# A change to a kernel

A Trainium2 kernel in raw Bass. Each change is traced through the code before it is run; then its result is given, and at the end why.

## The inputs

From the reference program:

~~~python
D_MODEL = 1024
BATCH = 1
SEQ = 256
DEPTH = 1
HEAD_DIM = 64
N_DIFF_HEADS = D_MODEL // 2 // (2 * HEAD_DIM)
DIFF_WIDTH = N_DIFF_HEADS * 2 * HEAD_DIM
N_DIL_HEADS = D_MODEL // 2 // HEAD_DIM
DIL_WIDTH = N_DIL_HEADS * HEAD_DIM
MIX_WIDTH = DIFF_WIDTH + DIL_WIDTH
DIL_PATTERNS = ((128, 1), (512, 4), (2048, 16))
N_BUCKETS = 32
REL_MAX_DIST = 1024
Q_BLOCK = 128
N_EXPERTS = 16
EC_K = 2
D_FF = 256 * ((8 * D_MODEL // 3 + 255) // 256)
NORM_EPS = 1e-6
SUBLN_EPS = 1e-5
NEG = -1e30
DEPTH_2 = 2
GRID_W = 64
CTX_LEN = 256
N_MIXERS = 3
ROPE_THETA = 10000.0
LN_EPS = 1e-5
RMS_EPS = 1e-6
D_FF_2 = 4 * D_MODEL
MLA_HEADS = 8
MLA_Q_RANK = 512
MLA_KV_RANK = 256
MLA_NOPE = 128
MLA_ROPE = 64
MLA_V = 128
NA_HEADS = 16
NA_HEAD_DIM = D_MODEL // NA_HEADS
NA_WIN_ROWS = 8
NA_WIN_COLS = 16
GQA_HEAD_DIM = 128
GQA_Q_HEADS = D_MODEL // GQA_HEAD_DIM
GQA_KV_HEADS = GQA_Q_HEADS // 4
GQA_GROUP = GQA_Q_HEADS // GQA_KV_HEADS
_drawn_inputs = setup_inputs
def setup_inputs(seed=0):
    out = dict(first_inputs(seed))
    for name, value in second_inputs(seed + 1).items():
        if name != "x":
            out[name + "_2"] = value
    return out
def setup_inputs(seed=0):
    import zlib
    import numpy as np
    out = dict(_drawn_inputs(seed))
    spreads = {}
    factors = {'lam_q1': 3.134,
     'lam_q2': 8.0,
     'subln_g': 4.225,
     'norm2_g': 3.586,
     'norm_f_g': 2.85,
     'mla_q_norm_2': 8.0,
     'mla_kv_norm_2': 8.0,
     'na_b_qkv_2': 8.0,
     'na_rpb_2': 8.0}
    for name, (base, spread) in spreads.items():
        noise = np.random.default_rng([zlib.crc32(name.encode()), seed]).standard_normal(out[name].shape)
        drawn = base * np.exp(spread * noise) if base else spread * noise
        out[name] = __import__('jax').numpy.asarray(drawn.astype(out[name].dtype))
    for name, factor in factors.items():
        out[name] = (out[name] * factor).astype(out[name].dtype)
    return out
~~~

## The kernel

This version passes the check below. Parts that the changes do not touch are left out, as marked.

~~~python
from contextlib import ExitStack
import numpy as np
import concourse.bass as bass
from concourse import mybir
F32 = mybir.dt.float32
ALU = mybir.AluOpType
ACT = mybir.ActivationFunctionType
AX = mybir.AxisListType
P = 128
D = 1024
KC = D // P
S = 256
NT = S // P
HD = 64
DIFF_HEADS, DIL_HEADS = 4, 8
HALF_W = D // 2
N_IN = 3 * D
N_EXPERTS = 16
CAP = 2 * S // N_EXPERTS
D_FF = 2816
FCH = D_FF // P
D_FF2 = 4096
MLA_HEADS, Q_RANK, KV_RANK, NOPE, ROPE = 8, 512, 256, 128, 64
# ... lines 24 to 62 left out
class Steps:
    def __init__(self, sem, names):
        self.sem, self.names, self.done = sem, list(names), 0
    def __call__(self, name):
        assert self.names[self.done] == name, (self.names[self.done], name)
        self.done += 1
        return 1
    def at(self, name):
        return self.names.index(name) + 1
class Count:
    def __init__(self, sem):
        self.sem, self.n = sem, 0
# ... lines 75 to 78 left out
    def __init__(self, mms, evac, on, last_of=()):
        self.mms, self.evac, self.on, self.last_of = mms, evac, on, last_of
def build(nc, A):
    ctx = ExitStack()
    with nc.Block(no_gpsimd_drain=True) as block, ctx:
        def sem(name):
            return ctx.enter_context(nc.semaphore(name))
        def sb(name, shape, on=None):
            return (on or ctx).enter_context(nc.sbuf_tensor(name, [P] + list(shape), F32))
        ps = ctx.enter_context(nc.psum_tensor("ps", [P, 8, 512], F32))
# ... lines 89 to 93 left out
        small = sb("small", [64])
        zeros = sb("zeros", [P])
# ... lines 96 to 104 left out
        job_done = Count(sem("job_done"))
# ... lines 106 to 125 left out
        released = {}
# ... lines 127 to 135 left out
        class Loop:
# ... lines 137 to 146 left out
            def arrived(self, pe, m, i):
                pe.wait_ge(slot_loaded[(self.n0 + i) % SLOTS], m * (16 * len(self.srcs) // SLOTS) + arrival[self.n0 + i])
                return self.n0 + i
# ... lines 150 to 177 left out
        def feed(sp, limit=None):
            while fed[0] < len(pieces) and (limit is None or fed[0] < limit):
                n = fed[0]
                if pieces[n] is None or (n >= SLOTS and n - SLOTS not in released):
                    return
                if n >= SLOTS:
                    sp.wait_ge(*released[n - SLOTS])
# ... lines 185 to 190 left out
        def arrived(pe, n):
            pe.wait_ge(slot_loaded[n % SLOTS], arrival[n])
        class Run:
            def __init__(self, jobs, banks=(0, 1, 2, 3)):
                self.jobs, self.banks = jobs, banks
                self.base = job_done.take(len(jobs))
                self.pos, self.count = [], {"act": 0, "dve": 0}
                self.first = {"act": job_act.take(sum(j.on == "act" for j in jobs)),
                              "dve": job_dve.take(sum(j.on == "dve" for j in jobs))}
                for j in jobs:
                    self.count[j.on] += 1
                    self.pos.append(self.count[j.on])
            def out_of(self, eng, i):
                j = self.jobs[i]
                s = job_act if j.on == "act" else job_dve
                eng.wait_ge(s.sem, self.first[j.on] + self.pos[i])
            def finished(self, eng):
# ... lines 208 to 213 stand in the diff
                    if i >= len(self.banks):
                        self.out_of(pe, i - len(self.banks))
                    bank = ps[:, self.banks[i % len(self.banks)], :]
                    for k, ((rows, lo, hi), lhsT, rhs, start, stop, tr, piece) in enumerate(j.mms):
                        if each is not None:
                            each(i, k)
                        if piece is not None and piece not in seen:
                            arrived(pe, piece)
                            seen.add(piece)
                        if tr:
                            last = nc.tensor.transpose(bank[0:rows, lo:hi], lhsT, rhs)
                        else:
                            last = nc.tensor.matmul(bank[0:rows, lo:hi], lhsT, rhs, start=start, stop=stop)
                    last.then_inc(job_done.sem, 1)
                    for piece in j.last_of:
                        released[piece] = (job_done.sem, self.base + i + 1)
            def ev(self, eng, on, lo=0, hi=None):
                for i, j in list(enumerate(self.jobs))[lo:hi]:
                    if j.on == on:
                        eng.wait_ge(job_done.sem, self.base + i + 1)
                        s = job_act if on == "act" else job_dve
                        j.evac(ps[:, self.banks[i % len(self.banks)], :]).then_inc(s.sem, 1)
        class Pass(Run):
            def __init__(self, jobs, banks, per, used=None):
                super().__init__(jobs, banks)
                self.per, self.used = per, used
            def part(self, i):
                w = 512 // self.per
                return ps[:, self.banks[i // self.per], w * (i % self.per):w * (i % self.per) + w]
            def pe(self, pe, free=None, beside=None, lo=0, hi=None):
                depth = len(self.jobs[0].mms)
                for k in range(depth)[lo:hi]:
                    if beside is not None:
                        beside(k)
                    for i, j in enumerate(self.jobs):
                        if k == 0 and free is not None:
                            free(pe, i)
                        _, lhsT, rhs, _, _, _, piece = j.mms[k]
                        if i == 0:
                            arrived(pe, piece)
                        last = nc.tensor.matmul(self.part(i), lhsT, rhs, start=(k == 0 and i % self.per == 0),
                                                stop=(k == depth - 1), skip_group_check=True)
                        if k == depth - 1:
                            last.then_inc(job_done.sem, 1)
                    if self.used is not None:
                        if k < depth - 1:
                            last.then_inc(self.used, 1)
                            released[piece] = (self.used, k + 1)
                        else:
                            released[piece] = (job_done.sem, self.base + len(self.jobs))
            def ev(self, eng, on):
                for i, j in enumerate(self.jobs):
                    if j.on == on:
                        eng.wait_ge(job_done.sem, self.base + (i // self.per + 1) * self.per)
                        j.evac(self.part(i)).then_inc((job_act if on == "act" else job_dve).sem, 1)
        class Turned(Pass):
# ... lines 270 to 276 left out
            def pe_scaled(self, pe, diag):
                for c in range(KC):
# ... lines 279 to 281 left out
                    last.then_inc(job_done.sem, 1)
# ... lines 283 to 288 left out
            def pe(self, pe, normed):
                for t in range(NT):
                    normed(pe, t)
                    for c in range(KC):
                        last = nc.tensor.transpose(self.part(c)[:, t * P:t * P + P], self.y[:, t, c * P:(c + 1) * P], ident)
                        if t == NT - 1:
                            last.then_inc(job_done.sem, 1)
            def pe_together(self, pe):
                for c in range(KC):
                    for t in range(NT):
                        last = nc.tensor.transpose(self.part(c)[:, t * P:t * P + P], self.y[:, t, c * P:(c + 1) * P], ident)
                    last.then_inc(job_done.sem, 1)
        class TurnedProducts:
# ... lines 302 to 312 left out
            def pe(self, pe, rows_free):
                H, T, run_t = self.H, self.T, self.run_t
                for g in range(len(self.ids)):
                    arrived(pe, self.ids[g])
                    if g == 1:
                        rows_free(pe)
                    if g >= 4:
                        pe.wait_ge(self.combined, g - 3)
                    W, sums = self.weights(g)
                    bank = 2 * (g % 4)
                    products = [(0, 0, W["11"], H["11"]), (0, 1, W["12"], H["21"]), (1, 2, W["22"], T[4]), (0, 3, sums[3], T[3]),
                                (1, 0, sums[1], T[1]), (0, 2, sums[2], T[2]), (1, 1, sums[4], H["22"])]
                    turned = {4: 1, 3: 2, 5: 3, 2: 4}
                    for n in (0, 1, 6, 4, 3, 5, 2) if g == 0 else range(7):
                        b, at, lhs, rhs = products[n]
                        if g == 0 and n < 2:
                            for c in range(4 * n, 4 * n + 4):
                                run_t.out_of(pe, c)
                        if g == 0 and n in turned:
                            pe.wait_ge(self.turned_sums, turned[n])
                        if n == 3:
                            pe.wait_ge(self.weight_sums, 2 * g + 1)
                        if n == 6:
                            pe.wait_ge(self.weight_sums, 2 * g + 2)
                        for k in range(4):
                            last = nc.tensor.matmul(ps[:, bank + b, at * P:at * P + P], lhs[:, k, :], rhs[:, k, :],
                                                    start=(k == 0), stop=(k == 3), skip_group_check=True)
                    last.then_inc(self.done, 1)
                    released[self.ids[g]] = (self.done, g + 1)
# ... lines 342 to 357 left out
            def turn_sums(self, dve):
                H, T, run_t = self.H, self.T, self.run_t
# ... lines 360 to 412 left out
        def transposes(n, src, dst, scale=None, bias=None):
            jobs = []
            for c in range(n):
                mms = [((P, t * P, t * P + P), src(t, c), ident, True, True, True, None) for t in range(NT)]
                ev, on = turn(c, dst(c), scale and scale(c), bias and bias(c), S)
                jobs.append(Job(mms, ev, on))
            return jobs
        def vc(i):
            return vcol[:, i:i + 1]
        class Attention:
# ... lines 423 to 430 left out
            def finished(self, eng):
                eng.wait_ge(out_done.sem, self.b["o"] + len(self.units))
            def pe(self, pe):
                for _ in self.pe_units(pe):
                    pass
            def pe_units(self, pe):
# ... lines 437 to 454 left out
                def times_values(u):
                    nt, nk = self.units[u]["nt"], 4 // self.units[u]["nt"]
                    pe.wait_ge(probT_sb.sem, self.b["ts"] + u + 1)
                    if u >= 1:
                        pe.wait_ge(out_done.sem, self.b["o"] + u)
                    for t in range(nt):
                        for c in range(nk):
                            col = (c * nt + t) * P
                            v = self.units[u]["v"](c)
                            o = 256 * (u % 2) + t * P
                            last = nc.tensor.matmul(ps[:, self.bank + 3, o:o + v.shape[1]], self.probsT[:, u % 2, col:col + P],
                                                    v, start=(c == 0), stop=(c == nk - 1))
                    last.then_inc(pv_done.sem, 1)
# ... lines 468 to 498 left out
            def dve_units(self, dve, own, tally):
# ... lines 500 to 507 left out
                def results(u):
# ... lines 509 to 511 left out
                    for t in range(unit["nt"]):
# ... lines 513 to 515 left out
                        if unit.get("minus") is not None:
# ... lines 517 to 522 left out
                for u, unit in enumerate(self.units):
# ... lines 524 to 538 left out
                    if unit.get("minus") is not None:
# ... lines 540 to 546 left out
        class PairAttention:
            PROBS, TURNS = 3, 3
            def __init__(self, name, units, pairs, probs, probsT, evac):
                self.units, self.pairs, self.probs, self.probsT, self.evac = units, pairs, probs, probsT, evac
                self.per = len(units) // len(pairs)
                self.scored, self.top, self.exped, self.inverse, self.scaled, self.turned, self.copied, self.valued, self.out = \
                    (sem(f"{name}_{n}") for n in ("scored", "top", "exp", "inverse", "scaled", "turned", "copied",
                                                  "valued", "out"))
            def finished(self, eng):
                eng.wait_ge(self.out, len(self.pairs))
# ... lines 557 to 563 stand in the diff
                        pe.wait_ge(self.top, 2 * (u - 1))
                    for b, lo, hi, lhsT, rhs, start, stop in self.units[u]["scores"]:
                        last = nc.tensor.matmul(ps[:, 2 * (u % 2) + b, lo:hi], lhsT, rhs, start=start, stop=stop,
                                                skip_group_check=True)
                    last.then_inc(self.scored, 1)
                def turn_over(u):
                    for b in range(2):
                        i = 2 * u + b
                        pe.wait_ge(self.scaled, i + 1)
                        if i >= self.TURNS:
                            pe.wait_ge(self.copied, i - self.TURNS + 1)
                        for c in range(4):
                            last = nc.tensor.transpose(ps[:, 4 + i % self.TURNS, c * P:c * P + P],
                                                       self.probs[:, u % self.PROBS, b, c * P:c * P + P], ident)
                        last.then_inc(self.turned, 1)
                def times_values(j):
                    pe.wait_ge(self.copied, 2 * self.per * (j + 1))
                    if j >= 1:
                        pe.wait_ge(self.out, j)
                    for out, lhsT, rhs, start, stop in self.pairs[j]["values"](ps[:, 7, 256 * (j % 2):256 * (j % 2) + S],
# ... lines 584 to 598 stand in the diff
                j, t = divmod(u, self.per)
                if j >= 2:
                    act.wait_ge(self.valued, j - 1)
                src = ps[:, 4 + i % self.TURNS, :].rearrange("p (c q) -> p c q", c=4)
                dst = self.probsT[j % 2][:, b, :, t * P:t * P + P]
                return nc.scalar.activation(dst, src, ACT.Identity)
            def act(self, act):
                for u in range(len(self.units) + 1):
# ... lines 607 to 614 left out
                    if u >= 1:
                        for b in range(2):
                            self.copy(act, u - 1, b).then_inc(self.copied, 1)
            def dve(self, dve):
# ... lines 619 to 635 left out
                self.result(dve, len(self.pairs) - 1)
# ... lines 637 to 639 left out
        class HeadPairs:
            PROBS, TURNS = 3, 2
            def __init__(self, name, units, values, out, probs, probsT):
                self.units, self.values, self.out_tile, self.probs, self.probsT = units, values, out, probs, probsT
                self.pairs = len(units) // NT
                self.scored, self.top, self.exped, self.inverse, self.scaled, self.turned, self.copied, self.valued, self.out = \
                    (sem(f"{name}_{n}") for n in ("scored", "top", "exp", "inverse", "scaled", "turned", "copied",
                                                  "valued", "out"))
            def finished(self, eng):
                eng.wait_ge(self.out, self.pairs)
# ... lines 650 to 655 stand in the diff
                    if u >= 2:
                        pe.wait_ge(self.exped, 2 * (u - 1))
                    for b, lo, hi, lhsT, rhs, start, stop in self.units[u]:
                        last = nc.tensor.matmul(ps[:, 2 * (u % 2) + b, lo:hi], lhsT, rhs, start=start, stop=stop,
                                                skip_group_check=True)
                    last.then_inc(self.scored, 1)
                def turn_over(u):
                    for b in range(2):
                        i = 2 * u + b
                        pe.wait_ge(self.scaled, i + 1)
                        if i >= self.TURNS:
                            pe.wait_ge(self.copied, i - self.TURNS + 1)
# ... lines 668 to 671 left out
                def times_values(j):
                    pe.wait_ge(self.copied, 2 * NT * (j + 1))
                    if j >= 2:
                        pe.wait_ge(self.out, j - 1)
                    for b in range(2):
                        for c in range(4):
                            last = nc.tensor.matmul(ps[:, 6 + j % 2, S * b:S * b + S], self.values(2 * j + b, c),
                                                    self.probsT[j % 2][:, b, c, :], start=(c == 0), stop=(c == 3),
                                                    skip_group_check=True)
                    last.then_inc(self.valued, 1)
                scores(0)
                scores(1)
                for u in range(n):
                    turn_over(u)
                    if u >= NT and u % NT == 0:
# ... lines 687 to 693 stand in the diff
                        for b in range(2):
                            act.wait_ge(self.top, 2 * u + b + 1)
                            if u >= self.PROBS:
# ... lines 697 to 702 left out
                    if u >= 1:
                        j, t = divmod(u - 1, NT)
                        for b in range(2):
# ... lines 706 to 709 left out
                            nc.scalar.activation(self.probsT[j % 2][:, b, :, t * P:t * P + P],
                                                 ps[:, 4 + i % self.TURNS, :].rearrange("p (c q) -> p c q", c=4),
                                                 ACT.Identity).then_inc(self.copied, 1)
            def dve(self, dve):
# ... lines 714 to 733 left out
                result(self.pairs - 1)
        class FirstAttention:
            def __init__(self, units, probs, probsT, fill):
                self.units, self.probs, self.probsT, self.fill = units, probs, probsT, fill
                self.scored, self.top, self.exped, self.inverse, self.scaled, self.turned, self.copied, self.valued, self.out = \
                    (sem(f"a1_{n}") for n in ("scored", "top", "exp", "inverse", "scaled", "turned", "copied", "valued", "out"))
# ... lines 740 to 744 left out
            def finished(self, eng):
                eng.wait_ge(self.out, len(self.units))
# ... lines 747 to 749 left out
            def pe(self, pe):
                def scores(u):
# ... lines 752 to 754 left out
                    for t in range(NT):
                        for b in range(2):
                            rows = slice(HD * b, HD * b + HD)
# ... lines 758 to 760 left out
                def turn_over(u):
                    for b, i in enumerate(self.turns[u]):
                        pe.wait_ge(self.scaled, 4 * u + (4 if len(self.turns[u]) == 1 else 2 * b + 2))
                        if i >= 2:
                            pe.wait_ge(self.copied, i - 1)
# ... lines 766 to 771 left out
                def times_values(u):
                    pe.wait_ge(self.copied, self.turns[u][-1] + 1)
                    if u >= 2:
                        pe.wait_ge(self.out, u - 1)
                    for out, lhsT, rhs, start, stop in self.units[u]["values"](ps[:, 4 + u % 2, 0:S], self.probsT[u % 2]):
                        last = nc.tensor.matmul(out, lhsT, rhs, start=start, stop=stop, skip_group_check=True)
                    last.then_inc(self.valued, 1)
# ... lines 779 to 789 left out
            def act(self, act, between):
                n = len(self.units)
                for u in range(n + 1):
# ... lines 793 to 801 left out
                    if u >= 1:
                        for b, i in enumerate(self.turns[u - 1]):
# ... lines 804 to 806 left out
                            nc.scalar.activation(self.probsT[(u - 1) % 2][:, b, :, :].rearrange("p c q -> p (c q)"),
                                                 ps[:, 2 + i % 2, :], ACT.Identity).then_inc(self.copied, 1)
# ... lines 809 to 893 left out
        def ln_names():
            return [f"ln_{n}{t}" for t in range(NT) for n in ("var", "done")]
# ... lines 896 to 920 left out
        def ln_act(act, acts, dves, which=""):
            act.wait_ge(dves.sem, dves.at("ln_var" + which))
            nc.scalar.activation(small[:, 42:44], small[:, 40:42], ACT.Sqrt).then_inc(acts.sem, acts("ln_sd" + which))
# ... lines 924 to 930 left out
        def ada_piece(pe, layer, i, base, bank0, first=0, last_k=KC - 1):
# ... lines 932 to 939 left out
            released[n] = (ada_done.sem, base + i + 1)
        def ada_jobs(layer, half, rows):
            jobs = []
            for b in range(2):
                chunk = 24 * half + 12 * b
                mms = [((P, P * c, P * c + P), rows[:, b, P * c:P * c + P], ident, True, True, True, None) for c in range(3)]
                def ev(bank, chunk=chunk):
                    src = bank[:, 0:ADA_W].rearrange("p (c j s) -> p j c s", c=3, j=4)[:, :, :, 0:2]
                    dst = modc[:, layer, chunk:chunk + 12, :].rearrange("p (j c) s -> p j c s", c=3)
                    add = vcol[:, V_ADA + 48 * layer + chunk:V_ADA + 48 * layer + chunk + 12]\
                        .rearrange("p (j c o) -> p j c o", c=3, o=1).to_broadcast([P, 4, 3, 2])
                    return nc.vector.tensor_tensor(dst, src, add, ALU.add)
# ... lines 952 to 959 left out
        def plan_square(w, rows=3):
            where = {}
# ... lines 962 to 990 left out
        early = ExitStack()
# ... lines 992 to 1003 left out
        a1 = Steps(sem("p1_act"), ["sq0", "sd", "h1", "silu", "lam"])
        v1 = Steps(sem("p1_dve"), ["zeros", "var", "inv", "h0", "cols", "lamsum", "scp"])
# ... lines 1006 to 1013 left out
        run_v = Run(cjobs[0:1])
# ... lines 1015 to 1017 left out
        def projections():
            jobs = []
            cols = [0, 512, 1536, 2048]
            for n in range(16):
                lo = cols[n // 4] + (n % 4) * P
                mms = [((P, 0, S), slot(id_in[k], N_IN)[:, lo:lo + P], hT[:, k, :], k == 0, k == KC - 1, False, id_in[k])
# ... lines 1024 to 1027 left out
        def value_jobs():
            jobs = []
            for n, lo in enumerate((1024, 2560)):
                for t in range(NT):
                    mms = [((P, 0, 512), hT[:, k, t * P:(t + 1) * P], slot(id_in[k], N_IN)[:, lo:lo + 512],
# ... lines 1033 to 1041 left out
        def _(pe):
# ... lines 1043 to 1053 left out
            def free(pe, i):
                run_p.out_of(pe, 2 * i)
                run_p.out_of(pe, 2 * i + 1)
            def beside(k):
# ... lines 1058 to 1080 left out
        def _(act):
# ... lines 1082 to 1084 left out
            rows = [("ada_b_2", V_ADA, 96), ("norm1_g", V_N1, 8), ("norm2_g", V_N2, 8), ("c_2", V_C, 8),
# ... lines 1086 to 1097 left out
            act.wait_ge(v1.sem, v1.at("zeros"))
# ... lines 1099 to 1102 left out
            nc.scalar.activation(small[:, 0:NT], small[:, 0:NT], ACT.Sqrt).then_inc(a1.sem, a1("sd"))
            act.wait_ge(v1.sem, v1.at("inv"))
            nc.scalar.activation(h[:, 1, :], x[:, 1, :], ACT.Identity, scale=small[:, 1:2]).then_inc(a1.sem, a1("h1"))
# ... lines 1106 to 1118 left out
        def _(dve):
            nc.vector.memset(zeros[:, :], 0.0).then_inc(v1.sem, v1("zeros"))
# ... lines 1121 to 1154 left out
        units = []
# ... lines 1156 to 1210 left out
        def moe_piece(e, i):
# ... lines 1212 to 1216 left out
            rows = down_d[bass.ds(e * D_FF, D_FF), :].rearrange("(p c) f -> p c f", p=P)
# ... lines 1218 to 1242 left out
        LEAD, PAIRS = 6, GROUPS // 4
# ... lines 1244 to 1273 left out
        pairs = Loop(pair_srcs, PAIRS)
# ... lines 1275 to 1278 left out
        ids_x = {}
# ... lines 1280 to 1290 left out
        id_nao = plan_square(A["na_w_o_2"].rearrange("l (k p) f -> p (l k) f", p=P), 2)
# ... lines 1292 to 1295 left out
        GATES = ((0, 2), (0, 5), (1, 2), (1, 5))
        def store_gate(eng, n):
            layer, which = GATES[n]
# ... lines 1299 to 1329 left out
        def out_jobs():
            jobs = []
            for t in range(NT):
                for half in range(2):
                    mms = [((P, 0, 512), hT[:, k, t * P:(t + 1) * P], sq_at(id_out, k, 512 * half, 512 * half + 512),
# ... lines 1335 to 1339 left out
        def turned_jobs():
            jobs = []
            for t in range(NT):
                for b in range(2):
                    mms = [((P, c * P, c * P + P), h[:, t, (4 * b + c) * P:(4 * b + c + 1) * P], ident, True, True, True, None)
                           for c in range(4)]
                    dst = hT[:, 4 * b:4 * b + 4, t * P:(t + 1) * P]
                    def ev(bank, b=b, dst=dst):
                        src = bank.rearrange("p (c s) -> p c s", c=4)
                        return nc.vector.tensor_copy(dst, src) if b else nc.scalar.activation(dst, src, ACT.Identity)
# ... lines 1350 to 1550 left out
        def modulated(layer, which, s, dst, off=0):
# ... lines 1552 to 1554 left out
        def gate_jobs(layer, which, s, gB, on=None):
            jobs = []
            for half in range(2):
                mms = [((P, c * P, c * P + P), mod(layer, which, 4 * half + c, s).to_broadcast([P, P]), ident,
# ... lines 1559 to 1570 left out
        def square_jobs(oT, where, s, gB):
            jobs = []
            for t in range(NT):
                for half in range(2):
                    mms = [((P, 0, 512), oT[:, k, t * P:(t + 1) * P], sq_at(where, k, 512 * half, 512 * half + 512),
                            k == 0, k == KC - 1, False, where[k][0]) for k in range(KC)]
                    part = streams[s][:, t, 512 * half:512 * half + 512]
                    gate = gB[:, 512 * half:512 * half + 512]
                    jobs.append(Job(mms, lambda bank, part=part, gate=gate: gated(bank, part, gate), "dve",
                                    sorted({n for n, _ in where.values()}) if (t, half) == (1, 1) else ()))
            return jobs
        class LatentAttention:
            def __init__(self, s, ids, buf, banks):
                self.s, self.buf = s, buf
                name = f"mla{s}"
                hT, qT, cq, ckv, kpe, cqT, ckvT, qpe, qpeT = (buf[k] for k in
# ... lines 1587 to 1591 left out
                for t in range(NT):
                    mms = [((P, 0, Q_RANK), hT[:, k, t * P:(t + 1) * P],
# ... lines 1594 to 1598 left out
                for t in range(NT):
                    mms = [((P, 0, w), hT[:, k, t * P:(t + 1) * P], slot(ids["dkv"][0], KC * w)[:, k * w:(k + 1) * w],
# ... lines 1601 to 1623 left out
                for t in range(NT):
                    mms = [((P, 0, 512), cqT[:, k, t * P:(t + 1) * P], uq(k, 0, 0), k == 0, k == 3, False,
# ... lines 1626 to 1628 left out
                for hh in range(MLA_HEADS):
                    mms = [((P, 0, S), uq(k, hh * (NOPE + ROPE), NOPE), cqT[:, k, :], k == 0, k == 3, False,
# ... lines 1631 to 1640 left out
                for hh in range(MLA_HEADS):
                    mms = [((P, 0, S), slot(ids["ukv"][k], 2 * D)[:, 256 * hh:256 * hh + P], ckvT[:, k, :], k == 0, k == 1,
# ... lines 1643 to 1645 left out
                for t in range(NT):
                    for half in range(2):
                        def wv(k, half=half):
                            return slot(ids["ukv"][k], 2 * D).rearrange("p (h f) -> p h f", f=256)[:, 4 * half:4 * half + 4, P:256]
                        mms = [((P, 0, 512), ckvT[:, k, t * P:(t + 1) * P], wv(k), k == 0, k == 1, False, ids["ukv"][k])
# ... lines 1651 to 1655 left out
                self.a = Steps(sem(f"{name}_act"), rms_names(4) if s else ["sq0", "sq1", "sd_q", "sq2", "sq3", "sd_kv"])
                self.v = Steps(sem(f"{name}_dve"), ["var", "norms"] if s else ["var_q", "norm_q", "var_kv", "norms", "rope_q"])
                if s == 0:
                    units = []
                    for j in range(MLA_HEADS // 2):
                        for t in range(NT):
# ... lines 1662 to 1666 left out
                            for n, rot in enumerate((kpeTc, kpeT)):
                                for b in range(2):
                                    rows = slice(HD * b, HD * b + HD)
# ... lines 1670 to 1745 left out
            def tokens_act(self, act):
# ... lines 1747 to 1753 left out
                def root(i, after, name):
                    act.wait_ge(v.sem, v.at(after))
                    nc.scalar.activation(small[:, i:i + 2], small[:, i:i + 2], ACT.Sqrt).then_inc(a.sem, a(name))
# ... lines 1757 to 1832 left out
        buf = {"hT": hT, "qT": sb("c_qT", [KC, S], ex), "qpe": sb("c_qpe", [NT, 512], ex), "qpeT": sb("c_qpeT", [4, S], ex)}
# ... lines 1834 to 1843 left out
        gB = view(buf["qpe"], 1, D)[:, 0, :]
        m_relu, m_h1 = view(buf["qT"], 4, 512)[:, 0:2, :], view(buf["qT"], 4, 512)[:, 2:4, :]
        CB = (4, 5, 6, 7)
        run_ada1 = Run(ada_jobs(1, 0, rows0[:, 0:2, :]), (6, 7))
        lat = LatentAttention(1, ids_c, buf, CB)
# ... lines 1849 to 1859 left out
        def ctx_w(name, k, lo, n):
            piece = slot(ids_c[name + str(k // 2)], 2 * D)
            return piece[:, (k % 2) * D + lo:(k % 2) * D + lo + n]
        jobs = []
        for n in range(KC):
            mms = [((P, 0, S), ctx_w("nk", k, n * P, P), buf["hT"][:, k, :], k == 0, k == KC - 1, False, ids_c[f"nk{k // 2}"])
# ... lines 1866 to 1869 left out
        jobs = []
        for t in range(NT):
            for half in range(2):
                mms = [((P, 0, 512), buf["hT"][:, k, t * P:(t + 1) * P], ctx_w("nv", k, 512 * half, 512), k == 0, k == KC - 1,
                        False, ids_c[f"nv{k // 2}"]) for k in range(KC)]
                def ev(bank, t=t, half=half):
                    part = slice(512 * half, 512 * half + 512)
                    return nc.vector.tensor_tensor(cx[:, t, part], bank, vbc[:, part], ALU.add)
                jobs.append(Job(mms, ev, "dve"))
        run_nv = Pass(jobs, CB, 1, nv_used)
        ca = Steps(sem("ctx_act"), ["ln_sd", "ln_sd2"])
        cv = Steps(sem("ctx_dve"), ["ln_var", "ln_done", "ln_var2", "ln_done2"])
# ... lines 1882 to 1953 left out
        def expert_act(act, e, beside=None):
# ... lines 1955 to 1958 left out
            nc.scalar.activation(hgT[:, 0:512], ps[:, 3, :], ACT.Identity, scale=0.5).then_inc(e_trA, 1)
# ... lines 1960 to 1962 left out
            nc.scalar.activation(ye[:, 0:512], ps[:, UP, :], ACT.Identity).then_inc(e_yA, 1)
        def expert_dve(dve, e, beside=None):
# ... lines 1965 to 1985 left out
        def _(pe):
# ... lines 1987 to 2049 left out
            def straight(e):
                def piece(i):
# ... lines 2052 to 2062 left out
            with pe.Fori(0, PAIRS) as m:
                for d in range(2):
                    def piece(i):
# ... lines 2066 to 2119 left out
        def _(act):
            nc.scalar.activation(small[:, 63:64], zeros[:, 0:1], ACT.Identity).then_inc(e_sc, 1)
# ... lines 2122 to 2158 left out
            act.dma_start(kc_dram, buf["qT"][:, :, :].rearrange("p k s -> p (k s)")).then_inc(kc_stored, 16)
            expert_act(act, FINAL)
        @block.vector
        def _(dve):
# ... lines 2163 to 2206 left out
            for t in range(NT):
                for half in range(2):
                    last = gated(ps[:, CB[2 * t + half], :], cx[:, t, 512 * half:512 * half + 512],
                                 gB[:, 512 * half:512 * half + 512])
# ... lines 2211 to 2222 left out
        gB = sb("gB", [D], second)
# ... lines 2224 to 2227 left out
        af, vf = Steps(sem("pf_act"), ["sq0", "sd"]), Steps(sem("pf_dve"), ["var", "diag"])
# ... lines 2229 to 2231 left out
        def _(act):
            nc.scalar.activation(small[:, 60:61], zeros[:, 0:1], ACT.Sqrt)
            act.wait_ge(e_add, 2 * N_EXPERTS + 1)
            nc.scalar.activation(gB[:, :], x[:, 0, :], ACT.Square, accum_out=inv_f[:, 0:1]).then_inc(af.sem, af("sq0"))
# ... lines 2236 to 2239 left out
            nc.scalar.activation(inv_f, inv_f, ACT.Sqrt).then_inc(af.sem, af("sd"))
# ... lines 2241 to 2244 left out
        def _(dve):
# ... lines 2246 to 2251 left out
            nc.vector.tensor_scalar(inv_f, inv_f, 1.0 / D, 1e-6, ALU.mult, ALU.add).then_inc(vf.sem, vf("var"))
            dve.wait_ge(af.sem, af.at("sd"))
            link(dve, nc.vector.reciprocal(inv_f, inv_f))
# ... lines 2255 to 2276 stand in the diff
            def _(sp):
                feed(sp)
            @block.scalar
            def _(act):
                att.finished(act)
# ... lines 2282 to 2290 stand in the diff
                    beside.act(act)
# ... lines 2292 to 2302 stand in the diff
                    for half in range(2):
                        i = 2 * t + half
                        run_w.ev(dve, "dve", i, i + 1)
                        run_w.out_of(dve, i)
# ... lines 2307 to 2309 left out
            def banks_free(eng):
                run_w.finished(eng)
            def normed(eng, t):
                eng.wait_ge(v.sem, v.at(f"ln_done{t}"))
            return banks_free, normed
        def mlp(name, layer, s, ids, banks_free, input_normed, prefetch=None, beside=None, tail=None, finish=None, mixed=None):
# ... lines 2316 to 2323 left out
            run_t = Turned(x, lambda c: hT[:, c, :], lambda c: fold[:, 0, c:c + 1], lambda c: fold[:, 1, c:c + 1],
                           (2, 3, 4, 5) if beside else (0, 1, 2, 3))
            a, v = Steps(sem(f"{name}_act"), ["ln_sd0", "ln_sd1"]), Steps(sem(f"{name}_dve"), ["gain"] + ln_names())
# ... lines 2327 to 2334 left out
            H = {"11": hT[:, upper, here], "12": hT[:, upper, there], "21": hT[:, lower, here], "22": hT[:, lower, there]}
            T = {i + 1: tokens[:, i, :, :] for i in range(4)}
# ... lines 2337 to 2372 left out
            def _(pe):
                if beside:
# ... lines 2375 to 2377 left out
                    pe.wait_ge(beside.rows_out, 1)
                else:
                    run_t.pe(pe, input_normed)
                def first(g):
# ... lines 2382 to 2413 left out
                    released[ids[1, g]] = (first_done.sem, fb + g + 1)
# ... lines 2415 to 2431 left out
                for g in range(FAST):
# ... lines 2433 to 2435 left out
                    if g < FAST - 1:
# ... lines 2437 to 2443 left out
                        released[ids[2, g]] = (mlp_used.sem, used + g + 1)
                    else:
# ... lines 2446 to 2448 left out
                        released[ids[2, g]] = (products_done.sem, pb + 7)
# ... lines 2450 to 2462 left out
                for g in range(FAST, GROUPS):
                    released[ids[2, g]] = (mlp_used.sem, used + FAST - 1 + 3)
# ... lines 2465 to 2595 left out
            def normed(eng, t):
                eng.wait_ge(v.sem, v.at(f"ln_done{t}"))
            return normed
        st = ExitStack()
        buf = {k: sb(f"x_{k}", shape, st) for k, shape in
               {"hT": [KC, S], "qT": [MLA_HEADS, S], "work": [3 * D], "ckv": [NT, KV_RANK + ROPE], "kpe": [NT, 2 * ROPE],
                "ckvT": [2, S], "qpeT": [4, S], "kT": [KC, S], "kpeT": [S], "va": [NT, D]}.items()}
        for i, (k, n) in enumerate((("cq", NT), ("cqT", 4), ("qpe", NT))):
            buf[k] = buf["work"][:, D * i:D * (i + 1)].rearrange("p (a b) -> p a b", a=n)
        lat = LatentAttention(0, ids_x, buf, (0, 1, 2, 3))
# ... lines 2606 to 2608 left out
        def _(pe):
            pe.wait_ge(vf.sem, vf.at("diag"))
            lat.tokens_pe(pe)
            lat.run_q.finished(pe)
            lat.att.pe(pe)
# ... lines 2614 to 2620 left out
        def _(act):
            lat.tokens_act(act)
            load_gate(act, 0, gB)
            lat.att.act(act)
        @block.vector
        def _(dve):
            lat.tokens_dve(dve)
            lat.att.dve(dve)
        class SecondHalf:
            def __init__(self):
                self.rows = ada_rows
# ... lines 2632 to 2638 left out
            def dve_rest(self, dve):
                dve.wait_ge(ada_done.sem, ada1_base + 2 * KC)
                dve.wait_ge(self.rows_out, 1)
                for b in range(2):
                    row = self.rows[:, b, :]
                    last = nc.vector.tensor_tensor(row, ps[:, 2 + b, 0:ADA_W], row, ALU.add)
                last.then_inc(self.rows_out, 1)
            def act(self, act):
                act.wait_ge(ada_done.sem, ada1_base + SPLIT)
# ... lines 2648 to 2655 stand in the diff
        window_loaded = sem("na_window_loaded")
        def load_window(act):
            act.wait_ge(rpb_stored, 16)
            for half in range(2):
# ... lines 2660 to 2665 left out
        class BiasTables:
            def __init__(self):
                self.cleared, self.ready = sem("na_zeros"), sem("na_tables")
            def pool(self, pool):
                banks_free(pool)
# ... lines 2671 to 2683 left out
        normed = mlp("mlp_x", 0, 0, mlp_x, banks_free, normed, load_window, second_half, tables, mixed=lat.att)
# ... lines 2685 to 2692 left out
        qT = kTc
        vb = gB
# ... lines 2695 to 2697 left out
        na_gain = sem("na_gain")
# ... lines 2699 to 2714 left out
        jobs = []
        for t in range(NT, 2 * NT):
            for half in range(2):
                mms = [((P, 0, 512), hT2[:, k, t * P:(t + 1) * P],
                        slot(id_nv[k // 2], 2 * D)[:, (k % 2) * D + 512 * half:(k % 2) * D + 512 * half + 512],
                        k == 0, k == KC - 1, False, id_nv[k // 2]) for k in range(KC)]
                def ev(bank, t=t, half=half):
                    return nc.vector.tensor_tensor(va(t)[:, 512 * half:512 * half + 512], bank,
                                                   vb[:, 512 * half:512 * half + 512], ALU.add)
                jobs.append(Job(mms, ev, "dve", id_nv if (t, half) == (3, 1) else ()))
        run_v = Run(jobs, (0, 1, 2, 3))
        run_a = Run(ada_jobs(1, 1, ada_rows), (4, 5))
        @block.tensor
        def _(pe):
# ... lines 2729 to 2731 left out
            run_qk.pe(pe, lambda pe: pe.wait_ge(second_half.rows_out, 2))
            pe.wait_ge(run_qk.combined, 6)
            run_v.pe(pe)
            pe.wait_ge(run_qk.combined, 7)
            run_a.pe(pe)
# ... lines 2737 to 2748 left out
        def _(dve):
            link(dve, nc.vector.tensor_scalar(bq[:, :], vcol[:, V_BQKV:V_BQKV + KC], HD ** -0.5, None, ALU.mult))
            run_qk.dve(dve, second_half.dve_rest)
# ... lines 2752 to 2754 left out
            last.then_inc(na_gain, 1)
            dve.wait_ge(na_loaded, 16)
            run_v.ev(dve, "dve")
            run_a.ev(dve, "dve")
            run_a.finished(dve)
# ... lines 2760 to 2763 left out
        oT = qT
        units, pairs_na = [], []
        for j in range(KC):
            for t in range(NT):
# ... lines 2768 to 2771 left out
                units.append({"scores": [(b, 0, 512, qT[HD * b:HD * b + HD, j, t * P:(t + 1) * P],
                                          kT[HD * b:HD * b + HD, j, :], True, True) for b in range(2)], "table": table})
            def values(bank, turned, j=j):
                return [(bank[32 * q:32 * q + 32, :], va(c)[:, P * j + 32 * q:P * j + 32 * q + 32], turned[:, q // 2, c, :],
                         c == 0, c == 3) for c in range(4) for q in range(4)]
            pairs_na.append({"values": values})
# ... lines 2778 to 2788 stand in the diff
            run_a.finished(sp)
            store_gate(sp, 2)
            store_gate(sp, 3)
            load_gate(sp, 2, gB)
            feed(sp)
        @block.scalar
        def _(act):
            att.act(act)
        @block.vector
        def _(dve):
# ... lines 2799 to 2805 stand in the diff
        out_ready = sem("out_ready")
        OUT_PARTS = [[(0, D)], [(0, 512), (512, D)]]
        def finish(dve, a, v, t):
            inv = small[:, 42 + t:43 + t]
# ... lines 2810 to 2821 left out
        normed = mlp("mlp_n", 1, 0, mlp_n, banks_free, normed, finish=finish, mixed=att)
# ... lines 2823 to 2850 left out
~~~

## The check

Each version is built for the chip and then run in the instruction-level simulator with its race detector on. The run must end, and the outputs must be finite and agree with the reference within bounds. A version can fail by a data race, a semaphore race, a deadlock, NaN or inf, wrong values, a read of memory that it has not written, or a refusal by the build. The simulator fills memory that was never written with NaN and refuses most reads of bytes that still belong to an earlier tile. The race detector takes semaphore waits and drains, with what follows from them, as order. Queue order serves between TensorE's matmuls and transposes, except in the row-tile case below; on another engine it does not order a compute instruction's write after an earlier compute instruction's read, whatever the distance. It also counts as data races, when nothing orders them, two engines on one PSUM bank and 32-partition quadrant, reads included; two matmuls from different row tiles of one tiling mode into one bank and quadrant; and two Pool instructions in which different Q7 cores both read or both write the same 16 partitions, the cores being counted from each operand's start partition. A wait on an engine's compute instruction covers its earlier compute instructions. Most reads of SBUF or PSUM bytes last written under another tensor's name are refused, padding included.

## Change 1, to the kernel above

~~~diff
--- before.py
+++ after.py
@@ -208,6 +208,16 @@
                 for on, s in (("act", job_act), ("dve", job_dve)):
                     if self.count[on]:
                         eng.wait_ge(s.sem, self.first[on] + self.count[on])
+            def pe_depth(self, pe, i, lo, hi):
+                j = self.jobs[i]
+                bank = ps[:, self.banks[i], :]
+                for (rows, a, b), lhsT, rhs, start, stop, _, piece in j.mms[lo:hi]:
+                    arrived(pe, piece)
+                    last = nc.tensor.matmul(bank[0:rows, a:b], lhsT, rhs, start=start, stop=stop)
+                if hi == len(j.mms):
+                    last.then_inc(job_done.sem, 1)
+                    for piece in j.last_of:
+                        released[piece] = (job_done.sem, self.base + i + 1)
             def pe(self, pe, lo=0, hi=None, each=None):
                 seen = set()
                 for i, j in list(enumerate(self.jobs))[lo:hi]:
@@ -557,7 +567,10 @@
             def column(self, kind, u, b):
                 at = 8 * kind + 2 * (u % 4) + b
                 return small[:, at:at + 1]
-            def pe(self, pe):
+            def all_but_last(self, eng):
+                eng.wait_ge(self.out, len(self.pairs) - 1)
+                eng.wait_ge(self.copied, 2 * len(self.units) - 2)
+            def pe(self, pe, free):
                 last_u = len(self.units) - 1
                 def scores(u):
                     if u >= 2:
@@ -584,15 +597,18 @@
                                                                                self.probsT[j % 2]):
                         last = nc.tensor.matmul(out, lhsT, rhs, start=start, stop=stop, skip_group_check=True)
                     last.then_inc(self.valued, 1)
+                self.last_values = lambda: times_values(len(self.pairs) - 1)
+                free(pe, 0)
                 scores(0)
+                free(pe, 1)
                 scores(1)
+                free(pe, 2)
                 for u in range(len(self.units)):
                     turn_over(u)
                     if u >= self.per and u % self.per == 0:
                         times_values(u // self.per - 1)
                     if u + 2 <= last_u:
                         scores(u + 2)
-                times_values(len(self.pairs) - 1)
             def copy(self, act, u, b):
                 i = 2 * u + b
                 act.wait_ge(self.turned, i + 1)
@@ -650,6 +666,8 @@
             def column(self, kind, u, b):
                 at = 8 * kind + 2 * (u % 4) + b
                 return small[:, at:at + 1]
+            def all_but_last(self, eng):
+                eng.wait_ge(self.out, self.pairs - 1)
             def pe(self, pe):
                 n = len(self.units)
                 def scores(u):
@@ -687,7 +705,7 @@
                         times_values(u // NT - 1)
                     if u + 2 < n:
                         scores(u + 2)
-                times_values(self.pairs - 1)
+                self.last_values = lambda: times_values(self.pairs - 1)
             def act(self, act):
                 for u in range(len(self.units) + 1):
                     if u < len(self.units):
@@ -2255,22 +2273,21 @@
             for t in range(NT):
                 last = nc.vector.tensor_scalar(diag[:, t, :], ident, inv_f[:, t:t + 1], None, ALU.mult)
             last.then_inc(vf.sem, vf("diag"))
-        def mixer_end(name, layer, s, att, o, oT, where, before=None, beside=None, lnb_free=None):
-            pre, act_pre, dve_post = before or ([], None, None)
-            run_pre = Run(pre)
-            run_t = Run(transposes(KC, lambda t, c: o[:, t, c * P:(c + 1) * P], lambda c: oT[:, c, :]) if o is not None else [])
-            run_w = Run(square_jobs(oT, where, s, gB), (4, 5, 6, 7))
-            a, v = Steps(sem(f"{name}_act"), ["pre", "ln_sd0", "ln_sd1"]), Steps(sem(f"{name}_dve"), ln_names())
+        def mixer_end(name, layer, s, att, oT, where, early, beside=None, lnb_free=None):
+            run_w = Run(square_jobs(oT, where, s, gB), (6, 4, 5, 7))
+            a, v = Steps(sem(f"{name}_act"), ["ln_sd0", "ln_sd1"]), Steps(sem(f"{name}_dve"), ln_names())
             gate_at = gate_loaded.n
             @block.tensor
             def _(pe):
+                att.all_but_last(pe)
+                run_w.pe_depth(pe, 0, 0, early)
+                att.last_values()
+                run_w.pe_depth(pe, 1, 0, early)
                 att.finished(pe)
-                pe.wait_ge(a.sem, a.at("pre"))
-                run_pre.pe(pe)
-                run_pre.finished(pe)
-                run_t.pe(pe)
-                run_t.finished(pe)
-                run_w.pe(pe)
+                for i in range(2):
+                    run_w.pe_depth(pe, i, early, KC)
+                for i in range(2, 4):
+                    run_w.pe_depth(pe, i, 0, KC)
                 if beside:
                     beside.pe_sum(pe)
             @block.sync
@@ -2282,9 +2299,7 @@
                 if lnb_free:
                     lnb_free(act)
                 load_ln(act, 1, layer, lnb)
-                last = act_pre(act) if act_pre else nc.scalar.activation(small[:, 60:61], zeros[:, 0:1], ACT.Identity)
-                last.then_inc(a.sem, a("pre"))
-                run_t.ev(act, "act")
+                nc.scalar.activation(small[:, 60:61], zeros[:, 0:1], ACT.Sqrt)
                 for t in range(NT):
                     ln_root(act, a, v, t)
                 if beside:
@@ -2292,11 +2307,6 @@
             @block.vector
             def _(dve):
                 att.finished(dve)
-                run_pre.ev(dve, "dve")
-                run_pre.finished(dve)
-                if dve_post:
-                    dve_post(dve)
-                run_t.ev(dve, "dve")
                 fold_ln(dve, fold, 0, layer, layer, 3)
                 dve.wait_ge(gate_loaded.sem, gate_at)
                 for t in range(NT):
@@ -2648,8 +2658,7 @@
                 row_out(self.rows[:, 0, :], 0, "act")
                 row_out(self.rows[:, 1, :], 1, "act").then_inc(self.rows_out, 1)
         second_half = SecondHalf()
-        banks_free, normed = mixer_end("mla0_end", 0, 0, lat.att, None, buf["qT"], ids_x["o"],
-                                       None, second_half)
+        banks_free, normed = mixer_end("mla0_end", 0, 0, lat.att, buf["qT"], ids_x["o"], KC - 2, second_half)
         st.close()
         window_st = ExitStack()
         naw = sb("na_window", [NA_HEADS, NA_WIN], window_st)
@@ -2778,11 +2787,17 @@
         att = PairAttention("na", units, pairs_na, probs, probsT, lambda j, bank: nc.vector.tensor_copy(oT[:, j, :], bank))
         @block.tensor
         def _(pe):
-            run_v.finished(pe)
-            run_a.finished(pe)
             pe.wait_ge(run_qk.stored, KC)
             pe.wait_ge(kc_loaded, 16)
-            att.pe(pe)
+            def free(pe, stage):
+                if stage == 0:
+                    run_v.out_of(pe, 0)
+                    run_v.out_of(pe, 1)
+                elif stage == 1:
+                    run_v.finished(pe)
+                else:
+                    run_a.finished(pe)
+            att.pe(pe, free)
         @block.sync
         def _(sp):
             run_v.finished(sp)
@@ -2799,7 +2814,7 @@
             dve.wait_ge(tables.cleared, 1)
             dve.wait_ge(tables.ready, 1)
             att.dve(dve)
-        banks_free, normed = mixer_end("na_end", 1, 0, att, None, oT, id_nao, lnb_free=lambda act: act.wait_ge(na_gain, 1))
+        banks_free, normed = mixer_end("na_end", 1, 0, att, oT, id_nao, KC - 1, lnb_free=lambda act: act.wait_ge(na_gain, 1))
         st.close()
         window_st.close()
         stored = sem("stored")
~~~

### Trace

1. Hunks in order.
- `Run.pe_depth`: issues mms `lo:hi` of one job into `banks[i]`; increments `job_done` only at full depth and records `released`.
- `PairAttention`: `all_but_last` waits on `out` and `copied`; `pe` takes `free`; the last `times_values` becomes `self.last_values`.
- `HeadPairs`: the same deferral; `all_but_last` waits on `out` only.
- `mixer_end`: run_pre, run_t and the step "pre" are gone; run_w moves to banks (6, 4, 5, 7); the PE order is new; ACT issues a bare Sqrt into `small[:, 60:61]`.
- Calls: mla0_end with early = KC - 2 = 6, na_end with early = KC - 1 = 7.
- na PE block: the waits `run_v.finished` and `run_a.finished` become three `free` stages.

2. mla0_end, job 0. HeadPairs has 4 pairs and 8 units. Turns use banks 4 and 5, values use bank `6 + j % 2`, scores use banks 0-3. Is bank 6 free? Its last values group is j = 2, and `out >= 3` says DVE has emptied it. Pair 3 goes to bank 7. Job 0 multiplies oT chunks k = 0..5, the heads of pairs 0, 1 and 2 if the result for j fills chunks 2j and 2j+1. The body of `result` is left out, but heads are indexed `2 * j + b` in the printed values call. `out >= 3` then covers all six chunks, and DVE's pair 3 result touches 6 and 7.

3. mla0_end, the rest. `last_values` waits `copied >= 2*NT*4 = 16`, every copy, so ACT has finished with banks 4 and 5. Job 1 in bank 4 follows on the same PE queue behind that wait. Next is `att.finished`, out >= 4, which frees bank 7. Jobs 0 and 1 take k = 6 and 7, then job 2 uses bank 5 and job 3 bank 7. All four banks are free when written.

4. na_end banks. There are 16 units and 8 pairs, with `per` = 2 and TURNS = 3, so turn i sits in bank 4 + i % 3. The last three are i = 29 in bank 6, i = 30 in bank 4 and i = 31 in bank 5. `all_but_last` waits out >= 7 and copied >= 30. Is 30 enough for bank 6? Thirty copies cover i = 0..29, so i = 29 has been read. Job 0 there reads oT chunks 0..6; the evacuation `tensor_copy(oT[:, j, :], bank)` for j = 0..6 is counted by out >= 7. The last pair writes chunk 7 only.

5. na_end, the last pair. `times_values(7)` waits copied >= 32 and out >= 7, then writes bank 7 columns 256..511. That releases bank 4 for job 1 and bank 5 for job 2. Job 3 in bank 7 comes after `finished`, out >= 8. The order 6, 4, 5, 7 matches the order in which the banks come free.

6. Accumulation. Job 0 opens a group in bank 6 and leaves it open while values run in bank 7 and job 1 opens in bank 4. Does some start clear job 0's bits? The Trainium skill's PSUM page limits the clearing to the bank written and the quadrants touched. No other matmul enters bank 6 or 4 before the groups close, so k = 6, 7 add onto the kept sums. Group checks would meet one open group per bank. Operands have K = 128, so no pair of row tiles meets in these banks.

7. Counting. With early < 8 the first calls give no increment. The closing calls go 0, 1, 2, 3, giving base+1..base+4, and `ev` waits `base + i + 1` in the same order. `ev` takes `banks[i % 4]`, equal to `banks[i]`. Job 3 has `last_of`, so `released` is recorded after all uses of the weights, before `feed(sp)` is traced.

8. Deadlock? PE now waits for W_o pieces before the last values. Their slots need earlier pieces released, by projections already issued; the printed feed in the na block waits on run_v, run_a and gate work, none needing the last pair. The mla sync lines are left out. DVE reaches `result(pairs - 1)` last, so out for the last pair but one does not need the deferred values. ACT's copy of the last pair waits `valued >= j - 1`: 6 for j = 7, produced by pairs 0..5 inside `pe`. No cycle appears.

9. na `free` stages. run_v has 4 DVE jobs in banks 0..3. Stage 0 waits on jobs 0 and 1, so banks 0 and 1 are free for `scores(0)`, which writes 2*(0%2)+b. Stage 1 waits for all run_v, then `scores(1)` writes banks 2 and 3. Stage 2 waits run_a (banks 4 and 5) before `turn_over(0)`. Bank 6, first used at i = 2, was last used by run_qk group 7; `stored >= KC` is still waited on first, though its increments are left out. q and k are read behind the same `stored` and `kc_loaded` waits.

10. Could ACT or DVE now write probs while run_v matmuls still read an aliased buffer? DVE issues `run_v.ev`, `run_a.ev` and `run_a.finished(dve)` before `att.dve`, so each `top` comes after all those matmuls. ACT's exp wait is left out here; the sister class waits `top`. Early scores alone therefore start no SBUF writer. DVE reading banks 2-5 while PE writes 0 and 1 is no bank conflict.

11. Removed waits. `pre` made PE follow ACT after attention. The `copied` total covers ACT's earlier instructions and `out` covers DVE's, so score banks are clear for `pe_sum`. With `o` None, run_t was empty at both calls, and `before` was None, so no data step is lost.

12. The bare Sqrt. It reads zeros and writes column 60. The previous writer of that column is ACT, followed by ACT work on which DVE's `out` depends, and `att.finished(act)` stands before the new write. Attention columns `8*kind + 2*(u%4) + b` stay below 60 for kinds up to 6, and ln uses the 40s. A later ACT write comes after ln waits on DVE. Sqrt of 0 is finite.

13. Lifetimes. The deferred values read probsT and va, and `st.close()` comes after mixer_end. ACT's prefetch into that space follows `att.finished(act)` on its queue, and out requires the last values. Both calls match the new signature; the parameter `early` only shadows the ExitStack locally.

14. Weighing. No fault was met. The riskiest access is job 0 of na_end writing bank 6 before the attention ends; `eng.wait_ge(self.copied, 2 * len(self.units) - 2)` closes it, as turn 29 is the last in that bank. The remaining risk lies in left-out lines: the mla feed, `stored`, and aliases. The forecast is a pass.

Verdict before the run: it passes the check (chance of passing: 87 in 100).

### Result

The version passed the check. It also gave the right result on a Trainium2 chip.

## Why change 1 passed

A near version failed with a data race:

~~~text
PsumBankConflict: PSUM bank conflict (core 0): PE WRITE(ps) and the earlier Activation READ(ps) both use PSUM bank 6, partitions 0-31, and nothing orders them: the earlier instruction is Activation instruction #438 and engine PE is only synchronized with Activation instructions through #437.
Prior Instruction I-9963 : ACT Activation wait:S[na_valued]>=6 out=[dt.float32@na_hT_set+3072:[[4096, 128], [256, 4], [1, 128]]] in=[dt.float32@ps_set+3072:[[4096, 128], [1, 512]], 0, 1, 0] func=ActivationFunctionType.Identity  update:S[na_copied]++1
[cut]
~~~

From that version to this one:

~~~diff
--- before.py
+++ after.py
@@ -570,4 +570,5 @@
             def all_but_last(self, eng):
                 eng.wait_ge(self.out, len(self.pairs) - 1)
+                eng.wait_ge(self.copied, 2 * len(self.units) - 2)
             def pe(self, pe, free):
                 last_u = len(self.units) - 1
~~~

The early products put job 0 into bank 6 before the attention has ended. In the `"na"` attention, `TURNS` is 3 and turns go to bank `4 + i % self.TURNS`, so bank 6 also holds every turn with `i % 3 == 2`. The last of these is i = 29, from u = 14, b = 1.

`eng.wait_ge(self.copied, 2 * len(self.units) - 2)` waits for 2 * 16 - 2 = 30 copies, that is i = 0..29, so ACT has read that turn before PE writes.

The near version lacks only this line. Its message names that copy: an Activation read of `ps_set+3072`, and 3072 = 6 * 512 is bank 6. The wait `S[na_valued]>=6` is `j - 1` with j = 7. Pair 7 copies i = 28..31, and only 29 lies in bank 6. `out >= 7` covers pairs 0..6 alone, and the last turn, i = 31, waits for `copied` >= 29. That reaches i = 28, likely #437, and leaves #438 open.

The rule comes from the message and the PSUM page: two engines on one bank and quadrant must be ordered. The `HeadPairs` version needs no such wait, because its two turn banks are 4 and 5.

The trace in hindsight. The forecast was right. Step 4 decided it: i = 29 in bank 6 and 30 copies, both of which recount correctly and match the near message. Steps 8 (the mla feed), 9 (`stored` and its increments), 10 (ACT's exp wait, inferred from the sister class), 12 (the kinds of column) and 13 (where the prefetch stands) rested partly on left-out lines, as did step 2 on the body of `result`. The simulator's pass settles these for its rules, and the chip run gave the right result.

To carry over. When a matmul is moved ahead of the end of a phase into a bank that the phase rotates through, find the last turn that falls in that bank and check that a waited count covers the read of that turn, not only the results of the earlier pairs.
